# A change to a kernel

A Trainium2 kernel in raw Bass. Each change is traced through the code before it is run; then its result is given, and at the end why.

## The inputs

From the reference program:

~~~python
D_MODEL = 1024
BATCH = 1
SEQ = 256
DEPTH = 1
DEC_BATCH = 8
DEC_SEQ = 4
PAST_LEN = 2048
PAGE_SIZE = 128
D_RNN = D_MODEL
N_GATE_BLOCKS = 8
GATE_BLOCK = D_RNN // N_GATE_BLOCKS
CONV_A_WIDTH = 4
RG_C = 8.0
D_CONF = D_MODEL
CONF_WIDTH = 31
N_EXPERTS = 32
TOP_K = 4
D_EXPERT = D_MODEL
SWIGLU_LIMIT = 7.0
SWIGLU_ALPHA = 1.702
EPS = 1e-6
D_IN = D_RNN + 2 * D_CONF + 2 * D_MODEL
kernel_name = 'hawk_conformer_moe_parallel_step'
_drawn_inputs = setup_inputs
def setup_inputs(seed: int = 0) -> dict:
    key = jax.random.key(seed)
    ks = jax.random.split(key, 40)
    f32 = jnp.float32
    nrm = lambda k, shape, s: jax.random.normal(k, shape, f32) * s
    L = DEPTH
    lam_u = jax.random.uniform(ks[10], (L, D_RNN), f32, minval=0.9, maxval=0.999)
    lam_s = lam_u ** (1.0 / RG_C)
    return {
        'x_prompt': nrm(ks[0], (BATCH, SEQ, D_MODEL), 1.0),
        'x_sample': nrm(ks[1], (DEC_BATCH, DEC_SEQ, D_MODEL), 1.0),
        'state_conv_a': nrm(ks[2], (L, DEC_BATCH, CONV_A_WIDTH - 1, D_RNN), 1.0),
        'state_h': nrm(ks[3], (L, DEC_BATCH, D_RNN), 0.5),
        'state_conf': nrm(ks[4], (L, DEC_BATCH, CONF_WIDTH - 1, D_CONF), 0.5),
        'g_mix': 1.0 + nrm(ks[5], (L, D_MODEL), 0.02),
        'w_in': nrm(ks[6], (L, D_MODEL, D_IN), D_MODEL ** -0.5),
        'w_conv_a': nrm(ks[7], (L, CONV_A_WIDTH, D_RNN), CONV_A_WIDTH ** -0.5),
        'b_conv_a': nrm(ks[8], (L, D_RNN), 0.02),
        'w_rg_a': nrm(ks[9], (L, N_GATE_BLOCKS, GATE_BLOCK, GATE_BLOCK), GATE_BLOCK ** -0.5),
        'b_rg_a': nrm(ks[11], (L, D_RNN), 0.02),
        'w_rg_x': nrm(ks[12], (L, N_GATE_BLOCKS, GATE_BLOCK, GATE_BLOCK), GATE_BLOCK ** -0.5),
        'b_rg_x': nrm(ks[13], (L, D_RNN), 0.02),
        'rg_lambda': jnp.log(lam_s) - jnp.log1p(-lam_s),
        'w_conf_dw': nrm(ks[14], (L, CONF_WIDTH, D_CONF), CONF_WIDTH ** -0.5),
        'b_conf_dw': nrm(ks[15], (L, D_CONF), 0.02),
        'g_conf_ln': 1.0 + nrm(ks[16], (L, D_CONF), 0.02),
        'b_conf_ln': nrm(ks[17], (L, D_CONF), 0.02),
        'w_conf_pw': nrm(ks[18], (L, D_CONF, D_MODEL), D_CONF ** -0.5),
        'b_conf_pw': nrm(ks[19], (L, D_MODEL), 0.02),
        'w_out': nrm(ks[20], (L, D_MODEL, D_MODEL), D_MODEL ** -0.5),
        'g_ffn': 1.0 + nrm(ks[21], (L, D_MODEL), 0.02),
        'w_router': nrm(ks[22], (L, D_MODEL, N_EXPERTS), D_MODEL ** -0.5),
        'b_router': nrm(ks[23], (L, N_EXPERTS), 0.01),
        'w_gate': nrm(ks[24], (L, N_EXPERTS, D_MODEL, D_EXPERT), D_MODEL ** -0.5),
        'b_gate': nrm(ks[25], (L, N_EXPERTS, D_EXPERT), 0.02),
        'w_up': nrm(ks[26], (L, N_EXPERTS, D_MODEL, D_EXPERT), D_MODEL ** -0.5),
        'b_up': nrm(ks[27], (L, N_EXPERTS, D_EXPERT), 0.02),
        'w_down': nrm(ks[28], (L, N_EXPERTS, D_EXPERT, D_MODEL), D_EXPERT ** -0.5),
        'b_down': nrm(ks[29], (L, N_EXPERTS, D_MODEL), 0.02),
        'g_final': 1.0 + nrm(ks[30], (D_MODEL,), 0.02),
    }
def setup_inputs(seed=0):
    import zlib
    import numpy as np
    out = dict(_drawn_inputs(seed))
    spreads = {}
    factors = {'b_rg_a': 12.833,
     'b_conf_ln': 3.131,
     'b_router': 3.109,
     'b_gate': 6.605,
     'b_up': 8.0,
     'b_down': 6.285,
     'g_final': 21.28,
     'b_rg_x': 5.056}
    for name, (base, spread) in spreads.items():
        noise = np.random.default_rng([zlib.crc32(name.encode()), seed]).standard_normal(out[name].shape)
        drawn = base * np.exp(spread * noise) if base else spread * noise
        out[name] = __import__('jax').numpy.asarray(drawn.astype(out[name].dtype))
    for name, factor in factors.items():
        out[name] = (out[name] * factor).astype(out[name].dtype)
    return out
~~~

## The kernel

This version passes the check below. Parts that the changes do not touch are left out, as marked.

~~~python
from contextlib import ExitStack
import numpy as np
import concourse.bass as bass
from concourse import mybir
from concourse.alu_op_type import AluOpType as ALU
ACT = mybir.ActivationFunctionType
F32 = mybir.dt.float32
BF16 = mybir.dt.bfloat16
I32 = mybir.dt.int32
AX_X = mybir.AxisListType.X
P = 128
D = 1024
NT = D // P
T_P = 256
SEQS, STEPS = 8, 4
T_S = SEQS * STEPS
T = T_P + T_S
TILES = 3
T_PAD = TILES * P
KA, KC = 4, 31
HA, HC = KA - 1, KC - 1
E = 32
CAP = 64
# ... lines 24 to 28 left out
SLOTS = 6
SLOT = 4096
MIX_CHUNKS = 14
TILE_ORDER = (2, 0, 1)
BK_GU, BK_D, BK_X, BK_SEL, BK_HT, BK_OUT = 0, 2, 3, 4, 5, 6
OUT_BANKS = (BK_OUT, BK_GU, BK_SEL)
def mixer_jobs():
# ... lines 36 to 53 left out
    jobs += [(n, "v") for n in ("out2", "out00", "ht2a", "ht2b", "out01", "logits2", "out10", "ht0a", "ht0b", "out11",
                                "logits0", "ht1a", "ht1b", "logits1", "rank")]
# ... lines 56 to 60 left out
def build(nc, A, O):
    with ExitStack() as ctx:
        def sb(name, shape, dt=F32):
            return ctx.enter_context(nc.sbuf_tensor(name, shape, dt))
        def sem(name):
            return ctx.enter_context(nc.semaphore(name))
        ring = sb("ring", [P, SLOTS, SLOT])
        acc = sb("acc", [P, TILES, D])
        par = sb("par", [P, NT, N_PAR])
        w_rg = sb("w_rg", [P, 2, NT, P])
        w_rt = sb("w_rt", [P, NT, E])
        b_rt = sb("b_rt", [P, E])
        g_mix = sb("g_mix_c", [P, NT])
# ... lines 74 to 80 stand in the diff
        stat = sb("stat", [P, 8 * TILES])
        lamw = sb("lamw", [P, 6, NT])
        lg = sb("lg", [P, TILES, E + 4])
        lgr = sb("lgr", [P, TILES, E + 4])
        top = sb("top", [P, TILES, 8])
        mask = sb("mask", [P, TILES, E])
        mask_h = sb("mask_h", [P, TILES, E], BF16)
        comb = sb("comb", [P, TILES, E])
        rank = sb("rank", [P, TILES, E])
        rnk2 = sb("rnk2", [P, TILES, E])
        counts = sb("counts", [P, E + 1], I32)
        cntf = sb("cntf", [P, E + 1])
        WS = 21400
        ws = sb("ws", [P, WS])
        at = [0]
        def take(words):
            at[0] += words
            assert at[0] <= WS, at
            return ws[:, at[0] - words:at[0]]
        TW = NT * T
        XA_W, VX_W = HA + T_P + SEQS * (HA + STEPS), HC + T_P + SEQS * (HC + STEPS)
        hn_w = take(TW)
        xa_w = take(NT * XA_W)
        vx_w = take(NT * VX_W)
        ga_w = take(2 * TW)
        vc_w = take(TW)
        xc_w = take(TW)
        ig_w = take(TW)
        sg_w = take(2 * T)
# ... lines 110 to 124 left out
        x_tok = ga_w[:, 0:TILES * D].rearrange("p (i d) -> p i d", i=TILES)
        junk = vc_w[:, 0:D]
        par_rows = xc_w[:, 0:D]
        sta_rows = xc_w[:, D:2 * D]
        stc_rows = ig_w[:, 0:2 * D].rearrange("p (h d) -> p h d", h=2)
        st_v = ga_w[:, TW:TW + 2 * D].rearrange("p (b d) -> p b d", b=2)
        st_x = ig_w[:, 0:2 * D].rearrange("p (b d) -> p b d", b=2)
        v_new = ig_w[:, 2 * D:2 * D + NT * T_S].rearrange("p (c t) -> p c t", c=NT)
        xa_new = ga_w[:, TW + 2 * D:TW + 2 * D + NT * SEQS * HA].rearrange("p (c t) -> p c t", c=NT)
        silu = [vx_w[:, TW + c * T:TW + (c + 1) * T] for c in range(NT - 1)] + [sg_w[:, T:2 * T]]
        st_h = vx_w[:, TW:TW + D]
        at[0] = 0
        h_tok = take(TILES * D).rearrange("p (i d) -> p i d", i=TILES)
        h_cm_w = take(NT * T_PAD)
        h_cm = h_cm_w.rearrange("p (k t) -> p k t", k=NT)
        spare = ws[:, 0:SLOT]
        g_fin = ws[:, SLOT:SLOT + D]
# ... lines 142 to 156 stand in the diff
        ps = ctx.enter_context(nc.psum_tensor("ps", [P, 8, 512], F32))
        def bank(j):
            return ps[:, j % 8, :]
        s_x = [sem(f"x{i}_loaded") for i in range(TILES)]
        s_par = sem("params_loaded")
        s_sta = sem("conv_a_and_h_state_loaded")
        s_stc = sem("conf_state_loaded")
# ... lines 164 to 168 left out
        s_spare = sem("last_chunk_loaded")
        s_first = sem("first_chunk_loaded")
        s_wrg = sem("gate_blocks_loaded")
        landed = [sem(f"slot{s}_landed") for s in range(SLOTS)]
        used = sem("chunks_used")
# ... lines 174 to 214 left out
        s_pickd = sem("down_bias_picks_ready")
        s_xg = sem("piece_inputs_gathered")
        s_xe = sem("piece_inputs_in_sbuf")
# ... lines 218 to 221 left out
        s_hid = sem("hidden_ready")
        s_htp = sem("hidden_turned")
        s_hts = sem("hidden_t_in_sbuf")
        s_stp = sem("selection_turned")
        s_sts = sem("selection_t_in_sbuf")
        s_y = sem("piece_output_in_sbuf")
        s_sc = sem("output_spread_to_tokens")
        s_add = sem("output_added")
# ... lines 230 to 242 left out
        def slot_half(n, h):
            return ring[:, n % SLOTS, h * HALF:(h + 1) * HALF]
        def w_in_cols(n, h):
            if n < 4:
                return D + h * D + n * 256
            return [0, 0, 3 * D, 3 * D, 4 * D, 4 * D][n - 4] + (n % 2) * 512 + h * 256
        def gu_chunk(e, q):
            return 6 * e - 3 + q
        def d_chunk(e, q):
            return 6 * e + 7 + q
        LAST_D = 6 * (E - 1) + 3
        N_CHUNKS = LAST_D + 1
        def slot_of(m):
            return (MIX_CHUNKS + m) % SLOTS
        def landed_by(m0, e=0):
            return 32 * ((MIX_CHUNKS + m0) // SLOTS + 1) + 32 * e
# ... lines 259 to 270 left out
        def load_rows(eng, rows):
            for name, r, n in rows:
                eng.dma_start(par_rows[r:r + n, :], A[name][0] if n > 1 else A[name]).then_inc(s_par, 16)
        def more_pieces(eng, most, piece, before=None, after=None):
            with eng.If(most > CAP):
                done = eng.alloc_register("pieces_done")
                eng.reg_mov(done, 0)
                with eng.Fori(1, -(-T // CAP)) as r:
                    if before is not None:
                        before(r)
                    with eng.Fori(0, E) as e:
                        count = eng.value_load(counts[0:1, bass.ds(e, 1)], min_val=0, max_val=T)
                        with eng.If(count > r * CAP):
                            piece(e, eng.snap(done), r)
                            eng.reg_add(done, done, 1)
                if after is not None:
                    after()
        with nc.Block() as block:
            @block.sync
            def _(sp):
# ... lines 291 to 297 left out
                for n in range(MIX_CHUNKS):
# ... lines 299 to 301 left out
                    if n == 4:
# ... lines 303 to 305 left out
                        sp.dma_start(b_rt[:], A["b_router"].to_broadcast([P, E])).then_inc(s_rt, 16)
                    if n >= SLOTS:
                        sp.wait_ge(filled, JOB[LAST_FILL[n - SLOTS]] + 1)
                    for h in range(2):
                        if n < 10:
                            c = w_in_cols(n, h)
                            dst = slot_half(n, h).rearrange("p (k n) -> p k n", k=NT)
                            sp.dma_start(dst, w_in[:, :, c:c + 256]).then_inc(landed[n % SLOTS], 16)
                        elif n < 12:
                            k = 4 * (n - 10) + 2 * h
                            dst = slot_half(n, h).rearrange("p (k n) -> p k n", k=2)
                            sp.dma_start(dst, w_pw[:, k:k + 2, :]).then_inc(landed[n % SLOTS], 16)
                        else:
                            dst = slot_half(n, h).rearrange("p (k n) -> p k n", k=4)
                            cols = slice((n - 12) * 512, (n - 11) * 512)
                            sp.dma_start(dst, w_out[:, 4 * h:4 * h + 4, cols]).then_inc(landed[n % SLOTS], 16)
                def load(e, m, slot, kind, q):
                    if type(m) is int and m < SLOTS:
                        sp.wait_ge(filled, JOB[LAST_FILL[MIX_CHUNKS - SLOTS + m]] + 1)
                    else:
                        sp.wait_ge(used, m - SLOTS + 1)
                    for h in range(2):
                        dst = ring[:, slot, h * HALF:(h + 1) * HALF]
# ... lines 329 to 332 left out
                        sp.dma_start(dst, src).then_inc(landed[slot], 16)
                def load_gu(e, q):
                    m = q - 1 if e == 0 else gu_chunk(e, q)
                    load(e, m, slot_of(m), "gu", q)
# ... lines 337 to 350 left out
                for h in range(2):
                    sp.dma_start(spare[:, h * HALF:(h + 1) * HALF],
                                 w_down[E - 1, :, SLOT + h * HALF:SLOT + (h + 1) * HALF]).then_inc(s_spare, 16)
                load_gu(1, 3)
                for q in range(2):
                    load(0, d_chunk(0, q), slot_of(d_chunk(0, q)), "d", q)
                most = longest(sp)
                with sp.Fori(2, E) as e:
                    for q in range(4):
                        load(e, gu_chunk(e, q), slot_of(gu_chunk(2, q)), "gu", q)
                    for q in range(2):
                        load(e - 1, d_chunk(e - 1, q), slot_of(d_chunk(1, q)), "d", q)
                load(E - 1, LAST_D, slot_of(LAST_D), "d", 0)
                def load_piece(e, n, r):
                    for q in range(6):
                        load(e, N_CHUNKS + 6 * n + q, slot_of(N_CHUNKS + q), "gu" if q < 4 else "d", q % 4)
# ... lines 367 to 373 left out
            def _(pool):
                pool.memset(ident[:], 0.0).then_inc(s_seed, 1)
                pool.memset(tri[:], 1.0).then_inc(s_seed, 1)
                pool.memset(ones[:], 1.0 / D).then_inc(s_const, 1)
                pool.memset(ones_h[:], 1.0).then_inc(s_const, 1)
                pool.wait_ge(s_seed, 1)
                pool.affine_select(out=ident[:], in_=ident[:], compare_op=ALU.not_equal, fill=1.0, base=0,
                                   pattern=[[-1, P]], channel_multiplier=1).then_inc(s_const, 1)
# ... lines 382 to 388 stand in the diff
                        pool.wait_ge(empt_a, EA(f"vb{cc}"))
                        v = vx[:, cc, HC:HC + T_P]
                        pool.tensor_tensor(v, v, sg[:, cc % 2, 0:T_P], ALU.mult).then_inc(s_v, 1)
                        v = vx[:, cc, HC + T_P:].rearrange("p (s t) -> p s t", s=SEQS)[:, :, HC:]
                        pool.tensor_tensor(v, v, sg[:, cc % 2, T_P:].rearrange("p (s t) -> p s t", s=SEQS),
                                           ALU.mult).then_inc(s_v, 1)
                    if c == 0:
# ... lines 396 to 400 left out
                    for cc in (c, c + 1):
                        pool.wait_ge(s_v, 2 * cc + 2)
                        v = vx[:, cc, HC + T_P:].rearrange("p (s t) -> p s t", s=SEQS)
                        w = par[:, cc, W_DW:W_DW + KC].unsqueeze(1).to_broadcast([P, SEQS, KC])
# ... lines 405 to 437 left out
                pool.dma_start(g_fin, A["g_final"].rearrange("(a d) -> a d", a=1).to_broadcast([P, D])).then_inc(s_gfin, 16)
                pool.wait_ge(s_store, N_STORES)
            @block.scalar
            def _(act):
# ... lines 442 to 465 left out
                for c in range(NT):
                    z = empty(f"va{c}")
                    act.copy(vx[:, c, HC:HC + T_P], z[:, 0:T_P])
                    act.copy(vx[:, c, HC + T_P:].rearrange("p (s t) -> p s t", s=SEQS)[:, :, HC:],
# ... lines 470 to 474 left out
                    if c == 0:
                        for i in range(4):
                            z = empty(f"stc{i}")
                            for c in range(2):
                                dst = vx[:, 2 * i + c, HC + T_P:].rearrange("p (s t) -> p s t", s=SEQS)[:, :, 0:HC]
                                ins = act.copy(dst, z[:, c * SEQS * HC:(c + 1) * SEQS * HC].rearrange("p (s t) -> p s t", s=SEQS))
                            ins.then_inc(empt_a, 1)
                for c in range(NT):
                    z = empty(f"xa{c}")
                    act.copy(xa[:, c, HA:HA + T_P], z[:, 0:T_P])
                    act.copy(xa[:, c, HA + T_P:].rearrange("p (s t) -> p s t", s=SEQS)[:, :, HA:],
                             z[:, T_P:T].rearrange("p (s t) -> p s t", s=SEQS)).then_inc(empt_a, 1)
                for name, st, b, r in (("vp", st_v, 0, HC), ("vs", st_v, 1, T_S), ("xp", st_x, 0, HA),
                                       ("xs", st_x, 1, SEQS * HA)):
                    for h in range(2):
                        act.copy(st[0:r, b, h * 512:(h + 1) * 512], empty(f"{name}{h}")[0:r, :]).then_inc(empt_a, 1)
# ... lines 491 to 526 left out
                for h in range(2):
                    act.copy(st_h[0:1 + SEQS, h * 512:(h + 1) * 512], empty(f"ho{h}")[0:1 + SEQS, :]).then_inc(empt_a, 1)
                for n, i in enumerate(TILE_ORDER):
# ... lines 530 to 534 left out
                    for s in range(3):
                        if s:
                            act.wait_ge(s_rest, 2 * n + s)
                        act.copy(h_split[:, s, i, :], h_tok[:, i, :]).then_inc(s_split, 1)
                for n, i in enumerate(TILE_ORDER):
                    act.wait_ge(s_neg, n + 1)
                    act.activation(comb[:, i, :], lg[:, i, 0:E], ACT.Exp, bias=stat[:, i:i + 1]).then_inc(s_exp, 1)
                def turned(k, b):
                    act.wait_ge(s_htp, k + 1)
                    act.copy(hid_t[:, b, :, :], ps[:, BK_HT, :].rearrange("p (k s) -> p k s", k=NT)).then_inc(s_hts, 1)
                def sigmoid(k):
                    act.wait_ge(s_gc, k + 1)
# ... lines 547 to 581 stand in the diff
                def norm_again():
                    act.wait_ge(s_sum, 1)
                    for i in range(TILES):
                        square(i, h_tok[:, i, :], 0)
                    for i in range(TILES):
                        root(i, 3 * TILES + i + 1, 3)
                more_pieces(act, most, piece, after=norm_again)
            @block.tensor
            def _(pe):
# ... lines 591 to 598 left out
                def turn(dst, src):
                    k = src.shape[0]
                    return nc.tensor.transpose(dst, src, ident[0:k, 0:k])
# ... lines 602 to 604 left out
                for c in range(NT):
                    ins = turn(z[:, c * N_PAR:(c + 1) * N_PAR], par_rows[0:N_PAR, c * P:(c + 1) * P])
# ... lines 607 to 609 left out
                for c in range(NT):
                    ins = turn(z[:, c * 32:(c + 1) * 32], sta_rows[0:32, c * P:(c + 1) * P])
                ins.then_inc(filled, 1)
                pe.wait_ge(s_xn, TILES)
                for k in range(NT):
                    z = fill(f"hn{k}")
                    for i in range(TILES):
                        n = min(P, T - i * P)
                        ins = turn(z[:, i * P:i * P + n], x_tok[0:n, i, k::NT])
# ... lines 619 to 626 left out
                def turn_conf_state():
                    pe.wait_ge(s_stc, 16)
                    rows = SEQS * HC // 2
                    for i in range(4):
                        z = fill(f"stc{i}")
                        for c in range(2):
                            for h in range(2):
                                src = stc_rows[0:rows, h, (2 * i + c) * P:(2 * i + c + 1) * P]
                                ins = turn(z[:, (2 * c + h) * rows:(2 * c + h + 1) * rows], src)
# ... lines 636 to 638 left out
                for n in range(4):
                    pe.wait_ge(landed[n % SLOTS], 32 * (n // SLOTS + 1))
# ... lines 641 to 645 left out
                def w_in_block(name, n0, tiles=range(NT)):
                    for c in tiles:
                        n = n0 + c // 4
                        pe.wait_ge(landed[n % SLOTS], 32 * (n // SLOTS + 1))
# ... lines 650 to 653 left out
                for name, r, src in (("vp", HC, lambda c: vx[:, c, T_P:T_P + HC]),
# ... lines 655 to 657 left out
                    for h in range(2):
                        z = fill(f"{name}{h}")
                        for c in range(4):
                            ins = turn(z[0:r, c * P:(c + 1) * P], src(4 * h + c))
# ... lines 662 to 682 left out
                for n in (10, 11):
                    pe.wait_ge(landed[n % SLOTS], 32 * (n // SLOTS + 1))
# ... lines 685 to 693 left out
                for h in range(2):
                    z = fill(f"ho{h}")
                    for c in range(4):
                        ins = turn(z[0:1 + SEQS, c * P:(c + 1) * P], xc[:, 4 * h + c, T_P - 1::STEPS])
                    ins.then_inc(filled, 1)
                for n in (12, 13):
                    pe.wait_ge(landed[n % SLOTS], 32 * (n // SLOTS + 1))
# ... lines 701 to 710 left out
                def turn_h(i):
                    pe.wait_ge(s_hn, TILE_ORDER.index(i) + 1)
                    for h in range(2):
                        z = fill(f"ht{i}{'ab'[h]}")
                        for k in range(4):
                            ins = turn(z[:, k * P:(k + 1) * P], h_tok[:, i, 4 * h + k::NT])
# ... lines 717 to 743 left out
                z = fill("rank")
# ... lines 745 to 750 left out
                def gather(k, b):
                    pe.wait_ge(s_sel, k + 1)
                    if not (type(k) is int and k == 0):
                        pe.wait_ge(s_xe, k)
                    for t in range(NT):
                        n = 0
                        for s in range(3):
                            for i in range(TILES):
                                ins = nc.tensor.matmul(ps[:, BK_X, t * CAP:(t + 1) * CAP], h_split[:, s, i, t::NT],
                                                       sel[:, b, i, :], start=(n == 0), stop=(n == 3 * TILES - 1))
                                n += 1
                    ins.then_inc(s_xg, 1)
                def gate_up(k, b, slots, fills, spread=None):
                    pe.wait_ge(s_xe, k + 1)
                    pe.wait_ge(s_pick, k + 1)
                    if not (type(k) is int and k == 0):
                        pe.wait_ge(s_gc, k)
                        pe.wait_ge(s_uc, k)
                    for h in range(2):
                        for m in range(2):
                            nc.tensor.matmul(ps[m * CAP:(m + 1) * CAP, BK_GU + h, :], pick[:, b, m, :],
                                             bias[:, h * 512:(h + 1) * 512], start=True, stop=False)
                    for t in range(NT):
                        q = t // 2
                        if t % 2 == 0 and slots[q] is not None:
                            pe.wait_ge(landed[slots[q]], fills[q])
                        elif t % 2 == 0:
                            pe.wait_ge(s_first, 32)
                        w = (first_gu if slots[q] is None else ring[:, slots[q], :]).rearrange("p (m k n) -> p m k n", m=2, k=2)
                        for h in range(2):
                            for m in range(2):
                                ins = nc.tensor.matmul(ps[m * CAP:(m + 1) * CAP, BK_GU + h, :], x_e[:, b, t, :],
                                                       w[:, m, t % 2, h * 512:(h + 1) * 512],
# ... lines 784 to 840 stand in the diff
                def fills_from(m0, n, e=0):
                    return [landed_by(m0 + q, e) for q in range(n)]
                assert JOB["rank"] % 8 != BK_X
                pe.wait_ge(empt_v, EV("logits1"))
                pe.wait_ge(s_split, 3 * TILES)
                pe.wait_ge(s_bz, 1)
                pe.wait_ge(s_bias, 48)
                gather(0, 0)
                pe.wait_ge(empt_v, EV("rank"))
# ... lines 850 to 895 stand in the diff
                steps = [0]
                def link(ins):
                    steps[0] += 1
                    ins.then_inc(ord_v, 1)
                    dve.wait_ge(ord_v, steps[0])
                def full(name):
# ... lines 902 to 908 left out
                def inverse_root(i, n, sums):
                    m = sums + 3 + i
                    dve.wait_ge(s_sq, n)
                    V.tensor_scalar(stat[:, m:m + 1], stat[:, m - 3:m - 2], 1.0 / D, EPS, ALU.mult, ALU.add).then_inc(s_ms, 1)
# ... lines 913 to 942 left out
                def convolve(c, taps, hist, src, dst, w_row, b_row, done):
                    s4 = src[:, :, hist + T_P:].rearrange("p c (s t) -> p c s t", s=SEQS)
                    d4 = dst[:, :, T_P:].rearrange("p c (s t) -> p c s t", s=SEQS)
                    base = c * (2 * taps)
                    for j in range(taps):
                        for n in range(4):
# ... lines 949 to 956 left out
                            else:
                                dve.wait_ge(done, base + (4 * (j - 1) + n + 1))
                                V.scalar_tensor_tensor(y, x, w, y, ALU.mult, ALU.add).then_inc(done, 1)
                with dve.Fori(0, NT // 2) as half:
                    c = half * 2
                    dve.wait_ge(s_v, c * 2 + 4)
                    base = c * (KC + 2)
                    for j in range(KC):
                        past = 0
                        if j == KC // 2:
# ... lines 967 to 970 left out
                            for n in range(2):
                                dve.wait_ge(s_conv, base + (CONV_MID - 3 + n))
# ... lines 973 to 977 left out
                        for n in range(2):
# ... lines 979 to 982 left out
                            else:
                                dve.wait_ge(s_conv, base + (2 * (j - 1) + n + 1 + (past if j != KC // 2 else 0)))
# ... lines 985 to 988 left out
                mean = full("mean")[:, 0:T].unsqueeze(1).to_broadcast([P, NT, T])
                V.tensor_tensor(vc[:, :, :], vc[:, :, :], mean, ALU.subtract).then_inc(empt_v, 1)
                with dve.Fori(1, NT // 2) as half:
# ... lines 992 to 997 left out
                inv = sg[:, 0, :].unsqueeze(1).to_broadcast([P, NT, T])
# ... lines 999 to 1015 left out
                first = slice(T_P, T, STEPS)
                link(V.tensor_tensor(h0[:], h0[:], aa[:, :, first], ALU.mult))
                link(V.tensor_tensor(ig[:, :, first], ig[:, :, first], h0[:], ALU.add))
                V.memset(aa[:, :, first], 0.0)
# ... lines 1020 to 1028 left out
                gain = g_ffn[:, :].unsqueeze(2).to_broadcast([P, NT, P])
                def complete(i, halves=(0, 1)):
                    for h in halves:
                        rows = T_S if i == 2 else P
                        z = full("out2")[h * T_S:(h + 1) * T_S, :] if i == 2 else full(f"out{i}{h}")
                        a = acc[0:rows, i, h * 512:(h + 1) * 512]
# ... lines 1035 to 1047 left out
                def choose(i):
# ... lines 1049 to 1055 left out
                    link(V.tensor_scalar(mask[:, i, :], lgr[:, i, 0:E], 3.0e38, None, ALU.is_equal))
# ... lines 1057 to 1072 left out
                choose(0)
                take_turned(1)
                choose(1)
                z = full("rank")
                zr = z[:, 0:TILES * E].rearrange("p (i e) -> p i e", i=TILES)
                link(V.scalar_tensor_tensor(rank[:, :, :], zr, 1.0, mask[:, :, :], ALU.add, ALU.mult))
                link(V.tensor_scalar(rank[:, :, :], rank[:, :, :], -1.0, None, ALU.add))
# ... lines 1080 to 1096 stand in the diff
                    z = ps[:, BK_X, :].rearrange("p (k s) -> p k s", k=NT)
                    V.tensor_tensor(x_e[:, b, :, :], z, gains, ALU.mult).then_inc(s_xe, 1)
                gate_ps = ps[0:CAP, BK_GU:BK_GU + 2, :].rearrange("p h n -> p (h n)")
                up_ps = ps[CAP:2 * CAP, BK_GU:BK_GU + 2, :].rearrange("p h n -> p (h n)")
                def clamp_gate(k, last_chunk):
                    dve.wait_ge(used, last_chunk + 1)
                    if not (type(k) is int and k == 0):
# ... lines 1104 to 1106 left out
                    V.tensor_scalar(u_e, up_ps, LIMIT, -LIMIT, ALU.min, ALU.max).then_inc(s_uc, 1)
                def hidden(k):
                    dve.wait_ge(s_uc, k + 1)
                    dve.wait_ge(s_gc, k + 1)
                    if not (type(k) is int and k == 0):
                        dve.wait_ge(s_htp, k)
                    V.scalar_tensor_tensor(hid, u_e, 1.0, g_e, ALU.add, ALU.mult).then_inc(s_prod, 1)
# ... lines 1114 to 1124 stand in the diff
                select(1, 1, rank)
                z = full("rank")
                link(V.tensor_copy(cntf[:, 0:E], z[:, TILES * E:(TILES + 1) * E]))
                link(V.tensor_reduce(cntf[:, E:E + 1], cntf[:, 0:E], AX_X, ALU.max))
                V.tensor_copy(counts[:, :], cntf[:, :]).then_inc(s_cnt, 1)
                V.tensor_copy(rnk2[:, :, :], rank[:, :, :]).then_inc(empt_v, 1)
                dve.wait_ge(empt_v, EV("rank"))
# ... lines 1132 to 1135 left out
                link(V.tensor_scalar(stat[:, 3:6], stat[:, 3:6], 1.0e-30, None, ALU.max))
                link(V.reciprocal(stat[:, 6:9], stat[:, 3:6]))
                for i in range(TILES):
                    ins = V.tensor_scalar(comb[:, i, :], comb[:, i, :], stat[:, 6 + i:7 + i], None, ALU.mult)
                link(ins)
                clamp_gate(0, 2)
                take_inputs(1, 1)
# ... lines 1143 to 1171 stand in the diff
                def piece(e, n, r):
                    k = E + n
                    dve.wait_ge(s_cnt, r + 1)
                    select(e, 0, rnk2)
                    take_inputs(k, 0)
# ... lines 1177 to 1184 stand in the diff
                        V.scalar_tensor_tensor(h_tok[:, i, :], acc[:, i, :], inv, g_fin, ALU.mult, ALU.mult).then_inc(s_fin, 1)
                def norm_again():
                    dve.wait_ge(s_fin, TILES)
                    V.memset(stat[:, 12:13], 0.0).then_inc(s_sum, 1)
                    final_norm(3 * TILES)
                dve.wait_ge(s_gfin, 16)
                final_norm(2 * TILES)
# ... lines 1192 to 1196 left out
_OUTS = [(1, T_P, D), (SEQS, STEPS, D), (1, 1, HA, D), (1, 1, D), (1, 1, HC, D), (1, SEQS, HA, D), (1, SEQS, D),
         (1, SEQS, HC, D)]
# ... lines 1199 to 1211 left out
~~~

## The check

Each version is built for the chip and then run in the instruction-level simulator with its race detector on. The run must end, and the outputs must be finite and agree with the reference within bounds. A version can fail by a data race, a semaphore race, a deadlock, NaN or inf, wrong values, a read of memory that it has not written, or a refusal by the build. The simulator fills memory that was never written with NaN and refuses most reads of bytes that still belong to an earlier tile. The race detector takes semaphore waits and drains, with what follows from them, as order. Queue order serves between TensorE's matmuls and transposes, except in the row-tile case below; on another engine it does not order a compute instruction's write after an earlier compute instruction's read, whatever the distance. It also counts as data races, when nothing orders them, two engines on one PSUM bank and 32-partition quadrant, reads included; two matmuls from different row tiles of one tiling mode into one bank and quadrant; and two Pool instructions in which different Q7 cores both read or both write the same 16 partitions, the cores being counted from each operand's start partition. A wait on an engine's compute instruction covers its earlier compute instructions. Most reads of SBUF or PSUM bytes last written under another tensor's name are refused, padding included.

## Change 1, to the kernel above

~~~diff
--- before.py
+++ after.py
@@ -74,7 +74,7 @@
         g_ffn = sb("g_ffn_c", [P, NT])
         ident = sb("ident", [P, P])
         ones = sb("ones", [P, P])
-        slot_no = sb("slot_no", [P, 2, CAP])
+        slot_no = sb("slot_no", [P, CAP])
         tri = sb("tri", [P, P], BF16)
         ones_h = sb("ones_h", [P, P], BF16)
         h0 = sb("h0", [P, NT, SEQS])
@@ -142,15 +142,15 @@
         h_split = take(3 * TILES * D // 2).bitcast(BF16).rearrange("p (s i d) -> p s i d", s=3, i=TILES)
         x_e = take(2 * NT * CAP).rearrange("p (b k s) -> p b k s", b=2, k=NT)
         hid_t = take(2 * NT * CAP).rearrange("p (b k s) -> p b k s", b=2, k=NT)
-        y_e = take(2 * D // 2).rearrange("p (b n) -> p b n", b=2)
+        y_e = take(D)
         first_gu = ws[:, at[0]:at[0] + SLOT]
         g_e = take(D)[0:CAP]
         sig_e = take(D)[0:CAP]
         u_e = take(D)[0:CAP]
         hid = take(D)[0:CAP]
         sel = take(2 * TILES * CAP // 2).bitcast(BF16).rearrange("p (b i s) -> p b i s", b=2, i=TILES)
-        sel_w = take(2 * TILES * 2 * CAP).rearrange("p (b i d s) -> p b i d s", b=2, i=TILES, d=2)
-        sel_t = take(2 * T_PAD).rearrange("p (b t) -> p b t", b=2)
+        sel_w = take(TILES * 2 * CAP).rearrange("p (i d s) -> p i d s", i=TILES, d=2)
+        sel_t = take(T_PAD)
         pick = take(2 * 3 * CAP).rearrange("p (b m s) -> p b m s", b=2, m=3)
         at[0] = max(at[0], WS - 2 * T - D)
         bias = take(D)
@@ -382,7 +382,7 @@
                 pool.wait_ge(s_seed, 2)
                 pool.affine_select(out=tri[:], in_=tri[:], compare_op=ALU.is_gt, fill=0.0, base=0,
                                    pattern=[[1, P]], channel_multiplier=-1).then_inc(s_const, 1)
-                pool.iota(slot_no[:], [[0, 2], [1, CAP]], base=0, channel_multiplier=0,
+                pool.iota(slot_no[:], [[1, CAP]], base=0, channel_multiplier=0,
                           allow_small_or_imprecise_dtypes=True).then_inc(s_const, 1)
                 for c in range(0, NT, 2):
                     for cc in (c, c + 1):
@@ -547,35 +547,42 @@
                     if not (type(k) is int and k == 0):
                         act.wait_ge(s_hid, k)
                     act.activation(sig_e, g_e, ACT.Sigmoid, scale=ALPHA).then_inc(s_sig, 1)
-                def selection(k, b):
-                    act.wait_ge(s_stp, k + 1)
-                    act.copy(sel_t[:, b, :], ps[:, BK_SEL, 0:T_PAD]).then_inc(s_sts, 1)
-                def output(k, b, last_chunk):
+                def selection(g):
+                    act.wait_ge(s_stp, g + 1)
+                    act.copy(sel_t, ps[:, BK_SEL, 0:T_PAD]).then_inc(s_sts, 1)
+                def output(k, d, last_chunk, bk=BK_D):
                     act.wait_ge(used, last_chunk + 1)
-                    act.copy(y_e[:, b, :], ps[:, BK_D, :]).then_inc(s_y, 1)
+                    for h in range(2):
+                        ins = act.copy(y_e[d * CAP:(d + 1) * CAP, h * 512:(h + 1) * 512], ps[h * CAP:(h + 1) * CAP, bk, :])
+                    ins.then_inc(s_y, 1)
                 sigmoid(0)
-                selection(0, 0)
                 turned(0, 0)
                 sigmoid(1)
                 output(0, 0, d_chunk(0, 1))
+                def expert(e, b, pair):
+                    if b == 0:
+                        selection(pair - 1)
+                    turned(e - 1, 1 - b)
+                    sigmoid(e)
+                    if type(e) is not int or e < E - 1:
+                        output(e - 1, 1 - b, d_chunk(e - 1, 1))
                 most = longest(act)
-                with act.Fori(1, E // 2) as pair:
-                    e = pair * 2
+                with act.Fori(1, E // 2 - 1) as pair:
                     for b in range(2):
-                        selection(e + (b - 1), 1 - b)
-                        turned(e + (b - 1), 1 - b)
-                        sigmoid(e + b)
-                        output(e + (b - 1), 1 - b, d_chunk(e + (b - 1), 1))
-                selection(E - 1, 1)
+                        expert(pair * 2 + b, b, pair)
+                expert(E - 2, 0, E // 2 - 1)
+                expert(E - 1, 1, E // 2 - 1)
+                selection(E // 2 - 1)
                 turned(E - 1, 1)
-                output(E - 1, 1, LAST_D)
+                output(E - 2, 0, d_chunk(E - 2, 1))
+                output(E - 1, 1, LAST_D, BK_X)
                 def piece(e, n, r):
                     sigmoid(E + n)
-                    selection(E + n, 0)
+                    selection(E // 2 + n)
                     turned(E + n, 0)
                     output(E + n, 0, N_CHUNKS + 6 * n + 5)
                 for i in range(TILES):
-                    act.wait_ge(s_add, TILES * (E - 1) + i + 1)
+                    act.wait_ge(s_add, TILES * (E // 2 - 1) + i + 1)
                     square(i, h_tok[:, i, :], 0)
                 for i in range(TILES):
                     root(i, 2 * TILES + i + 1, 3)
@@ -784,57 +791,57 @@
                                                        start=False, stop=(t == NT - 1))
                         if t % 2 and slots[q] is not None:
                             ins.then_inc(used, 1)
-                        if t % 2 and spread is not None and q < TILES:
+                        if t % 2 and spread is not None and q < TILES - 1:
                             spread(q)
-                def turn_both(k, b):
+                def turn_selection(k, g):
                     pe.wait_ge(s_selw, k + 1)
+                    if not (type(g) is int and g == 0):
+                        pe.wait_ge(s_sts, g)
+                    for i in range(TILES):
+                        ins = turn(ps[:, BK_SEL, i * P:(i + 1) * P], sel_w[:, i].rearrange("p d s -> p (d s)"))
+                    ins.then_inc(s_stp, 1)
+                def hidden_ready(k):
                     pe.wait_ge(s_hid, k + 1)
                     if not (type(k) is int and k == 0):
-                        pe.wait_ge(s_sts, k)
                         pe.wait_ge(s_hts, k)
-                    for i in range(TILES):
-                        ins = turn(ps[:, BK_SEL, i * P:(i + 1) * P], sel_w[:, b, i].rearrange("p d s -> p (d s)"))
-                    ins.then_inc(s_stp, 1)
+                def turn_hidden(k):
                     for t in range(NT):
                         ins = turn(ps[:, BK_HT, t * CAP:(t + 1) * CAP], hid[:, t::NT])
                     ins.then_inc(s_htp, 1)
-                def down(k, b, slots, fills, between=None):
+                def down_bias(k, b, bk=BK_D):
                     pe.wait_ge(s_hts, k + 1)
                     pe.wait_ge(s_pickd, k + 1)
                     if not (type(k) is int and k == 0):
-                        pe.wait_ge(s_y, k)
+                        if bk == BK_D:
+                            pe.wait_ge(s_y, k)
+                        else:
+                            pe.wait_ge(s_xe, k + 1)
                     for h in range(2):
-                        nc.tensor.matmul(ps[h * CAP:(h + 1) * CAP, BK_D, :], pick[:, b, 2, :],
+                        nc.tensor.matmul(ps[h * CAP:(h + 1) * CAP, bk, :], pick[:, b, 2, :],
                                          bias[:, h * 512:(h + 1) * 512], start=True, stop=False)
-                    order = (0, 1) if len(slots) == 2 else (1, 0)
-                    for q in order:
-                        if q < len(slots):
-                            pe.wait_ge(landed[slots[q]], fills[q])
-                            w = ring[:, slots[q], :]
-                        else:
-                            pe.wait_ge(s_spare, 32)
-                            w = spare
-                        w = w.rearrange("p (k n) -> p k n", k=4)
-                        for t in range(4):
-                            for h in range(2):
-                                ins = nc.tensor.matmul(ps[h * CAP:(h + 1) * CAP, BK_D, :], hid_t[:, b, 4 * q + t, :],
-                                                       w[:, t, h * 512:(h + 1) * 512],
-                                                       start=False, stop=(q == order[1] and t == 3))
-                        if q < len(slots):
-                            ins.then_inc(used, 1)
-                        if q == order[0] and between is not None:
-                            between()
-                def spread_tile(k, b, i, bk=None):
+                def down_half(b, q, w, last, bk=BK_D):
+                    w = w.rearrange("p (k n) -> p k n", k=4)
+                    for t in range(4):
+                        for h in range(2):
+                            ins = nc.tensor.matmul(ps[h * CAP:(h + 1) * CAP, bk, :], hid_t[:, b, 4 * q + t, :],
+                                                   w[:, t, h * 512:(h + 1) * 512], start=False, stop=(last and t == 3))
+                    return ins
+                def down(k, b, slots, fills):
+                    down_bias(k, b)
+                    for q in range(2):
+                        pe.wait_ge(landed[slots[q]], fills[q])
+                        down_half(b, q, ring[:, slots[q], :], q == 1).then_inc(used, 1)
+                def spread_tile(k, g, i, rows=P, bk=None):
                     if i == 0:
                         pe.wait_ge(s_y, k + 1)
-                        pe.wait_ge(s_sts, k + 1)
+                        pe.wait_ge(s_sts, g + 1)
                     if bk is None:
                         bk = BK_OUT
-                        if not (type(k) is int and k == 0 and i == 0):
-                            pe.wait_ge(s_add, TILES * k + i)
+                        if not (type(g) is int and g == 0 and i == 0):
+                            pe.wait_ge(s_add, TILES * g + i)
                     for h in range(2):
-                        ins = nc.tensor.matmul(ps[:, bk + h, :], sel_t[h * CAP:(h + 1) * CAP, b, i * P:(i + 1) * P],
-                                               y_e[h * CAP:(h + 1) * CAP, b, :], start=True, stop=True)
+                        ins = nc.tensor.matmul(ps[:, bk + h, :], sel_t[0:rows, i * P:(i + 1) * P],
+                                               y_e[0:rows, h * 512:(h + 1) * 512], start=True, stop=True)
                     ins.then_inc(s_sc, 1)
                 def slots_from(m0, n):
                     return [slot_of(m0 + q) for q in range(n)]
@@ -850,46 +857,61 @@
                 gate_up(0, 0, [None] + slots_from(0, 3), [None] + fills_from(0, 3))
                 gather(1, 1)
                 gate_up(1, 1, slots_from(gu_chunk(1, 0), 4), fills_from(gu_chunk(1, 0), 4))
-                turn_both(0, 0)
+                hidden_ready(0)
+                turn_hidden(0)
                 gather(2, 0)
                 down(0, 0, slots_from(d_chunk(0, 0), 2), fills_from(d_chunk(0, 0), 2))
-                def expert(e, b, since, spread=True, last=False):
+                def expert(e, b, pair, since):
                     gate_up(e, b, slots_from(gu_chunk(2, 0), 4), fills_from(gu_chunk(2, 0), 4, since),
-                            lambda i: spread_tile(e - 2, b, i))
-                    turn_both(e - 1, 1 - b)
-                    if not last:
+                            (lambda i: spread_tile(e - 2, pair - 1, i)) if b else None)
+                    hidden_ready(e - 1)
+                    if b:
+                        spread_tile(e - 2, pair - 1, TILES - 1)
+                    else:
+                        turn_selection(e - 1, pair - 1)
+                    turn_hidden(e - 1)
+                    if type(e) is not int or e < E - 1:
                         gather(e + 1, 1 - b)
-                    down(e - 1, 1 - b, slots_from(d_chunk(1, 0), 2), fills_from(d_chunk(1, 0), 2, since))
+                        down(e - 1, 1 - b, slots_from(d_chunk(1, 0), 2), fills_from(d_chunk(1, 0), 2, since))
                 most = longest(pe)
-                with pe.Fori(1, E // 2 - 1) as pair:
-                    e = pair * 2
+                for b in range(2):
+                    expert(2 + b, b, 1, b)
+                with pe.Fori(2, E // 2 - 1) as pair:
                     for b in range(2):
-                        expert(e + b, b, e + (b - 2))
-                expert(E - 2, 0, E - 4)
-                expert(E - 1, 1, E - 3, last=True)
-                turn_both(E - 1, 1)
-                def spread_before_last():
-                    pe.wait_ge(s_add, TILES * (E - 2))
-                    spread_tile(E - 2, 0, 0, OUT_BANKS[0])
-                    spread_tile(E - 2, 0, 1, OUT_BANKS[1])
-                    pe.wait_ge(s_sts, E)
-                    pe.wait_ge(s_hts, E)
-                    spread_tile(E - 2, 0, 2, OUT_BANKS[2])
+                        expert(pair * 2 + b, b, pair, pair * 2 + (b - 2))
+                expert(E - 2, 0, E // 2 - 1, E - 4)
+                expert(E - 1, 1, E // 2 - 1, E - 3)
+                slots, fills = slots_from(d_chunk(1, 0), 2), fills_from(d_chunk(1, 0), 2, E - 3)
+                down_bias(E - 2, 0)
+                pe.wait_ge(landed[slots[0]], fills[0])
+                down_half(0, 0, ring[:, slots[0], :], False).then_inc(used, 1)
+                hidden_ready(E - 1)
+                turn_selection(E - 1, E // 2 - 1)
+                turn_hidden(E - 1)
+                down_bias(E - 1, 1, BK_X)
+                pe.wait_ge(s_spare, 32)
+                down_half(1, 1, spare, False, BK_X)
+                pe.wait_ge(landed[slots[1]], fills[1])
+                down_half(0, 1, ring[:, slots[1], :], True).then_inc(used, 1)
+                pe.wait_ge(landed[slot_of(LAST_D)], landed_by(LAST_D))
+                down_half(1, 0, ring[:, slot_of(LAST_D), :], True, BK_X).then_inc(used, 1)
+                pe.wait_ge(s_add, TILES * (E // 2 - 1))
                 pe.wait_ge(s_gc, E)
                 pe.wait_ge(s_uc, E)
-                down(E - 1, 1, slots_from(LAST_D, 1), fills_from(LAST_D, 1), spread_before_last)
+                pe.wait_ge(s_hts, E)
                 for i in range(TILES):
-                    pe.wait_ge(s_add, TILES * (E - 2) + i + 1)
-                    spread_tile(E - 1, 1, i, OUT_BANKS[i])
+                    spread_tile(E - 1, E // 2 - 1, i, bk=OUT_BANKS[i])
                 def piece(e, n, r):
-                    k = E + n
-                    pe.wait_ge(s_add, TILES * k)
+                    k, g = E + n, E // 2 + n
+                    pe.wait_ge(s_add, TILES * g)
                     gather(k, 0)
                     gate_up(k, 0, slots_from(N_CHUNKS, 4), fills_from(N_CHUNKS, 4, n))
-                    turn_both(k, 0)
+                    hidden_ready(k)
+                    turn_selection(k, g)
+                    turn_hidden(k)
                     down(k, 0, slots_from(N_CHUNKS + 4, 2), fills_from(N_CHUNKS + 4, 2, n))
                     for i in range(TILES):
-                        spread_tile(k, 0, i)
+                        spread_tile(k, g, i, rows=CAP)
                 more_pieces(pe, most, piece)
             @block.vector
             def _(dve):
@@ -1080,17 +1102,19 @@
                 picks = ident[:, :].rearrange("p (m e) -> p m e", e=E)
                 def select(e, b, ranks):
                     for i in range(TILES):
-                        ins = V.tensor_scalar(sel[:, b, i, :], slot_no[:, 0, :], ranks[:, i, bass.ds(e, 1)], None, ALU.is_equal)
+                        ins = V.tensor_scalar(sel[:, b, i, :], slot_no[:, :], ranks[:, i, bass.ds(e, 1)], None, ALU.is_equal)
                     ins.then_inc(s_sel, 1)
                     for m in range(2):
                         ins = V.tensor_copy(pick[:, b, m, :], picks[:, m, bass.ds(e, 1)].to_broadcast([P, CAP]))
                     ins.then_inc(s_pick, 1)
-                def select_weighted(e, b, ranks):
+                def select_weighted(e, d, g, ranks):
+                    if d == 0 and not (type(g) is int and g == 0):
+                        dve.wait_ge(s_stp, g)
                     for i in range(TILES):
-                        ins = V.tensor_scalar(sel_w[:, b, i, :, :], slot_no[:, :, :], ranks[:, i, bass.ds(e, 1)],
+                        ins = V.tensor_scalar(sel_w[:, i, d, :], slot_no[:, :], ranks[:, i, bass.ds(e, 1)],
                                               comb[:, i, bass.ds(e, 1)], ALU.is_equal, ALU.mult)
                     ins.then_inc(s_selw, 1)
-                    V.tensor_copy(pick[:, b, 2, :], picks[:, 2, bass.ds(e, 1)].to_broadcast([P, CAP])).then_inc(s_pickd, 1)
+                    V.tensor_copy(pick[:, d, 2, :], picks[:, 2, bass.ds(e, 1)].to_broadcast([P, CAP])).then_inc(s_pickd, 1)
                 gains = g_ffn[:, :].unsqueeze(2).to_broadcast([P, NT, CAP])
                 def take_inputs(k, b):
                     dve.wait_ge(s_xg, k + 1)
@@ -1114,11 +1138,11 @@
                     dve.wait_ge(s_prod, k + 1)
                     dve.wait_ge(s_sig, k + 1)
                     V.tensor_tensor(hid, hid, sig_e, ALU.mult).then_inc(s_hid, 1)
-                def add_output(k, banks=(BK_OUT,) * TILES):
+                def add_output(g, banks=(BK_OUT,) * TILES):
                     for i in range(TILES):
-                        dve.wait_ge(s_sc, TILES * k + (i + 1))
-                        if not (type(k) is int and k == 0):
-                            dve.wait_ge(s_add, TILES * k + (i - TILES + 1))
+                        dve.wait_ge(s_sc, TILES * g + (i + 1))
+                        if not (type(g) is int and g == 0):
+                            dve.wait_ge(s_add, TILES * g + (i - TILES + 1))
                         V.tensor_tensor(acc[:, i, :], ps[:, banks[i]:banks[i] + 2, :].rearrange("p h n -> p (h n)"),
                                         acc[:, i, :], ALU.add).then_inc(s_add, 1)
                 select(0, 0, rank)
@@ -1143,29 +1167,31 @@
                 clamp_up(0)
                 hidden(0)
                 select(2, 0, rank)
-                select_weighted(0, 0, rank)
-                def expert(e, b, selection=True):
+                select_weighted(0, 0, 0, rank)
+                def expert(e, b, pair, first=False):
                     clamp_gate(e, gu_chunk(e, 3))
                     take_inputs(e + 1, 1 - b)
                     clamp_up(e)
                     hidden(e)
-                    add_output(e - 1)
-                    if selection:
+                    if b and not first:
+                        add_output(pair - 1)
+                    if type(e) is not int or e < E - 2:
                         select(e + 2, b, rank)
-                    select_weighted(e, b, rank)
-                expert(1, 1)
+                    select_weighted(e, b, pair, rank)
+                expert(1, 1, 0, first=True)
                 most = longest(dve)
-                with dve.Fori(1, E // 2 - 1) as pair:
-                    e = pair * 2
+                for b in range(2):
+                    expert(2 + b, b, 1)
+                with dve.Fori(2, E // 2 - 1) as pair:
                     for b in range(2):
-                        expert(e + b, b)
-                expert(E - 2, 0, selection=False)
+                        expert(pair * 2 + b, b, pair)
+                expert(E - 2, 0, E // 2 - 1)
                 clamp_gate(E - 1, gu_chunk(E - 1, 3))
                 clamp_up(E - 1)
                 hidden(E - 1)
-                select_weighted(E - 1, 1, rank)
-                add_output(E - 2, OUT_BANKS)
-                add_output(E - 1, OUT_BANKS)
+                select_weighted(E - 1, 1, E // 2 - 1, rank)
+                add_output(E // 2 - 2)
+                add_output(E // 2 - 1, OUT_BANKS)
                 def next_ranks(r):
                     dve.wait_ge(s_cnt, r)
                     V.tensor_scalar(rnk2[:, :, :], rnk2[:, :, :], -float(CAP), None, ALU.add).then_inc(s_cnt, 1)
@@ -1177,8 +1203,8 @@
                     clamp_gate(k, N_CHUNKS + 6 * n + 3)
                     clamp_up(k)
                     hidden(k)
-                    select_weighted(e, 0, rnk2)
-                    add_output(k)
+                    select_weighted(e, 0, E // 2 + n, rnk2)
+                    add_output(E // 2 + n)
                 def final_norm(n):
                     for i in range(TILES):
                         inv = inverse_root(i, n + i + 1, 0)
~~~

### Trace

**Step 1. The hunks in order.**
- `slot_no` goes from [P,2,CAP] to [P,CAP]; its iota follows.
- `y_e` becomes [P,1024], with rows by expert parity `d`. `sel_w` and `sel_t` lose their double buffer, so the two experts of a pair share one buffer (`d` is a column block).
- ACT: `selection(g)` runs once per pair. `output(k, d, ...)` makes two copies from BK_D or BK_X. The loop is reorganised.
- PE: `gate_up` spreads only for `q < TILES - 1`. `turn_both` is split, as is `down`. `spread_tile(k, g, i, rows, bk)` counts `s_sts` and `s_add` by pair. The drive loop and the tail are rewritten.
- DVE: `select_weighted(e, d, g, ranks)` waits on `s_stp`. `add_output(g)` runs once per pair, in odd experts. The tail adds two pairs.

**Step 2. Does the layout still fit?** In words: h_tok 3072, h_cm 3072, h_split 4608, x_e 1024, hid_t 1024 and y_e 1024 make 13824. The four buffers from g_e to hid add 4096, exactly the span of `first_gu` (SLOT), giving 17920. Then sel 192, sel_w 384, sel_t 384 and pick 384 give 19264. The `max` lifts this to 21400-576-1024 = 19800, and bias ends at 20824, under 21400. The second operand of the `sel_w` transpose view is [P, 128] contiguous per `i`, which is legal.

**Step 3. Are the copies of `output` legal and ordered?** `y_e[d*CAP:...]` is read from `ps[h*CAP:...]`, with starts at 0 or 64, which are quadrant starts. ScalarE reads PSUM and writes SBUF. Pair 0 fills rows 0-63 from expert 0 and rows 64-127 from expert 1. The K=128 matmul of `spread_tile` therefore reads written rows, after `pe.wait_ge(s_y, 2)`. The columns of `sel_t` for `d` are turned into rows d*64.., which matches `y_e`.

**Step 4. Single-buffer reuse.** `sel_w`, d=0 of pair 1: `dve.wait_ge(s_stp, g)` with g=1 waits for the transposes of pair 0, and the d=1 write follows that wait. `sel_t`, pair 1: ACT waits for `s_stp` 2, whose transposes are queued on PE behind `spread_tile(1, 0, 2)`, so the old reads are complete. `y_e` rows 0-63 for expert 2: `output(2, 0, ...)` waits for `used` of `down(2)`, issued behind the same spread. All three reuses are ordered.

**Step 5. PE, first trips, with counts of `used`.** `gate_up(0)` takes its first chunk from `first_gu`, so `used` reaches 3. `gate_up(1)` brings it to 7. `down(0)` brings it to 9.
`expert(2, 0, 1, 0)`: `gate_up(2)` has no spread because b=0, and `used` is 13. Then come `hidden_ready(1)`, `turn_selection(1, 0)` (`s_selw` 2), `turn_hidden(1)`, `gather(3, 1)` and `down(1)`; `used` is 15.
`expert(3, 1, 1, 1)`: `gate_up(3)` gets `lambda i: spread_tile(e - 2, pair - 1, i)`, that is k=1, g=0.

**Step 6. DVE, the same trips.** After `select_weighted(0, 0, 0, rank)`, `expert(1, 1, 0, first=True)` skips the addition and increments `s_selw` to 2. `expert(2, 0, 1)`: `clamp_gate(2, 12)` needs `used` 13, and `take_inputs(3, 1)` needs gather 3. `hidden(2)` needs `s_htp` 2, which `turn_hidden(1)` gives. There is no addition since b=0. Then come `select(4, 0)` and `select_weighted(2, 0, 1)`, which needs `s_stp` 1, already given. Everything up to here proceeds.
`expert(3, 1, 1)` begins with `clamp_gate(3, gu_chunk(3,3))`. Here gu_chunk(3,3) = 18-3+3 = 18, so `dve.wait_ge(used, last_chunk + 1)` waits for 19. Only after it and `hidden(3)` does `add_output(0)` come.

**Step 7. ACT, the same trips.** `expert(2, 0, 1)`: `selection(0)` gives `s_sts` 1. Then `turned(1, 1)`, `sigmoid(2)`, and `output(1, 1, 14)` with `used` 15 give `s_y` 2. ACT does not hold PE up.

**Step 8. Can `gate_up(3)` finish?** On entry it needs `s_xe` 4, `s_pick` 4, `s_gc` 3 and `s_uc` 3, and DVE's expert 2 has met them all.
- At t=1 (q=0), `used` becomes 16 and `spread(0)` runs. `s_y` 2 and `s_sts` 1 hold, and g==0 with i==0 skips the wait on `s_add`. `s_sc` becomes 1.
- At t=3 (q=1), `used` becomes 17 and 1 < TILES-1, so `spread_tile(1, 0, 1)` runs. With bk None and i=1 it issues `pe.wait_ge(s_add, TILES * g + i)`, that is s_add >= 1.

The question is who gives `s_add` 1. The increment is in `add_output(0)`, for tile 0. DVE reaches it only behind `clamp_gate(3, 18)`, which needs `used` >= 19. The increments to 18 and 19 are at t=5 and t=7 of the very `gate_up(3)` that stands at t=3.

**Step 9. Could some other increment open the wait?** `s_add` starts from zero on the additions' own count. `add_output(g)` for g=1 waits for `s_add` at 3+(i-3)=i, and the final ACT wait, 3*15+i+1, matches 16 pairs from zero. An extra increment in a left-out line would break those counts. ACT's later instructions never increment `used` or `s_add`. `used` comes only from PE, in order, and PE is blocked.

The old placement is the contrast. `add_output(e - 1)` stood in DVE's expert e, while PE spread e-2 in `gate_up(e)`. Addition k thus came in DVE expert k+1, before the clamp that waits for `gate_up(k+2)`. The new addition g sits in DVE expert 2g+3, and its spread is inside `gate_up(2g+3)`, before the chunks which the clamp of that same expert needs.

**Step 10. The remaining places.** The loop trip pair=2 would repeat the cycle: `gate_up(5)`, g=1, where i=0 waits for `s_add` 3 and i=1 for 4, which needs DVE's expert 5. In the tail, BK_X is taken by `down_bias(E - 1, 1, BK_X)` after `s_xe` 32, the last inputs having been read. The wait for `s_add` 45 is met by `add_output(E // 2 - 2)`, which comes after all of DVE's clamps. Nothing there is reached.

**Step 11. Weighing.** Before the stall, the buffers and banks in use (BK_SEL, BK_HT, BK_D and BK_OUT tile 0 among them) are ordered by the waits above, and no operand looks refusable. The stall does not depend on timing: PE waits for `s_add` 1, DVE for `used` 19, and each increment lies behind the other's wait. The forecast is a deadlock in expert 3, on every schedule.

Verdict before the run: it deadlocks (chance of passing: 3 in 100).

### Result

The version deadlocked.

~~~text
DeadlockException: Deadlock detected!
simulate(): machine quiescent with 41 timeline(s) still parked — deadlock:
  core 0 I-2338: parked on SemWait { wait: SyncWait { sync_type: semaphore, id: 176, ant_name: Some("output_added"), wait_mode: sem_ge_imm, wait_value: Some(1), wait_reg: None }, receive_overhead_ns: 29 }
  core 0 I-5069: parked on SemWait { wait: SyncWait { sync_type: semaphore, id: 120, ant_name: Some("chunks_used"), wait_mode: sem_ge_imm, wait_value: Some(19), wait_reg: None }, receive_overhead_ns: 11 }
  core 0 I-5507: parked on SemWait { wait: SyncWait { sync_type: semaphore, id: 96, ant_name: Some("barrier_Pool_Activation_PE_DVE_SP_gather"), wait_mode: sem_ge_imm, wait_value: Some(4), wait_reg: None }, receive_overhead_ns: 8 }
[cut]
~~~

## Trying a fix

Steps 8 and 9 found it: output_added at 1 is PE's `spread_tile(1, 0, 1)`, chunks_used at 19 is DVE's `clamp_gate(3, 18)`. Additions must move to the even expert, where the old order had them; step 10's tail, with `add_output(E // 2 - 2)` behind `clamp_gate(E - 1, ...)`, repeats the slip.

~~~diff
--- before.py
+++ after.py
@@ -1169,15 +1169,15 @@
                 select(2, 0, rank)
                 select_weighted(0, 0, 0, rank)
-                def expert(e, b, pair, first=False):
+                def expert(e, b, pair):
                     clamp_gate(e, gu_chunk(e, 3))
                     take_inputs(e + 1, 1 - b)
                     clamp_up(e)
                     hidden(e)
-                    if b and not first:
+                    if not b:
                         add_output(pair - 1)
                     if type(e) is not int or e < E - 2:
                         select(e + 2, b, rank)
                     select_weighted(e, b, pair, rank)
-                expert(1, 1, 0, first=True)
+                expert(1, 1, 0)
                 most = longest(dve)
                 for b in range(2):
@@ -1191,5 +1191,4 @@
                 hidden(E - 1)
                 select_weighted(E - 1, 1, E // 2 - 1, rank)
-                add_output(E // 2 - 2)
                 add_output(E // 2 - 1, OUT_BANKS)
                 def next_ranks(r):
~~~

Addition g now follows `hidden(2g + 2)`, so PE's `gate_up(2g + 3)` and `hidden_ready(2g + 2)` have every DVE count they need, and all three spreads proceed. Experts 2 to 30 give additions 0 to 14; the tail gives 15, so 48 stays the total. DVE now waits inside the even expert, but `select(e + 2)` is needed only by a later gather. Left-out waits over the moved buffers remain the main risk; passing is likely. Chance of passing: 82 in 100.

The patched version passed the check.

The pass confirms the even-expert placement and the tail deletion together, neither alone; the patched version was not run on a chip. It cures the fault. "must move" is too strong: adding ahead of the odd expert's clamp would also break the cycle. "needed only by a later gather" is false: `gate_up` needs `s_pick` from it. DVE now waits for the next `gate_up`'s spreads before it can issue `select(e + 2)`.

## Why change 1 failed

The deciding rule comes from the code: two in-order streams both stop for good when each stands at a wait whose only increment lies behind the other's wait. What protected these lines was `add_output(e - 1)` in every expert, so each addition was issued ahead of the clamp on the `gate_up` that held its spreads. A chip would hang too (not run there).

The trace in hindsight. The forecast was right, by the real cause, and step 8 decided it. Step 10 is false where it says "The wait for `s_add` 45 is met by `add_output(E // 2 - 2)`": PE would stop earlier, in `gate_up(31)`, at `spread_tile(29, 14, 1)` waiting for 3*14+1 = 43. That value comes from the same addition, behind `clamp_gate(E - 1, ...)`, which needs all of `gate_up(31)`. The failing version never got that far; the patched version has the tail mended.

Step 9 is false in one number: `add_output(1)` waits for `s_add` at `TILES * g + (i - TILES + 1)`, which is i+1, not i. Its conclusion stands, since the additions' own count still starts from zero. Step 3 names the wrong buffer: the columns of `sel_w` for `d` are turned into rows of `sel_t`. In step 8, `s_pick` 4 comes from `select(3, 1)` in DVE's expert 1, not from expert 2; the wait is met all the same.

The recounts of space (20824 words) and of `used` (3, 7, 9, 13, 15, 16, 17) hold. The deadlocked run settled nothing about the buffer reuse in step 4 beyond the first trips; the patched version ran through those reuses and passed.

To carry over. When additions are batched per pair and moved to another expert, walk both in-order streams for the first batch and for the tail. Check that each addition which frees the output banks is issued before any DVE wait whose increment comes only after the PE spread that waits for that addition.
